# A change to a kernel

A Trainium2 kernel in raw Bass. Each change is traced through the code before it is run; then its result is given, and at the end why.

## The inputs

From the reference program:

~~~python
D_MODEL = 1024
BATCH = 1
SEQ = 256
DEPTH = 2
D_CONV = D_MODEL
CONV_GROUPS = 8
SHORT_CONV_K = 3
D_RNN = D_MODEL
RNN_HEADS = 4
RNN_HEAD_DIM = D_RNN // RNN_HEADS
RNN_CONV_K = 4
LRU_C = 8.0
N_BRANCH = 2
D_FF = 2816
D_IN = 3 * D_CONV + 2 * D_RNN + N_BRANCH * D_MODEL
SPLITS = (D_CONV, 2 * D_CONV, 3 * D_CONV, 3 * D_CONV + D_RNN, 3 * D_CONV + 2 * D_RNN)
ALPHA = (2.0 * DEPTH) ** 0.25
BETA = (8.0 * DEPTH) ** -0.25
LN_EPS = 1e-5
DEPTH_2 = 1
CHUNK = 64
QBLK = 128
EPS = 1e-6
REC_HEADS = 4
REC_DK = 128
REC_DV = 128
REC_W = REC_HEADS * REC_DV
ATT_HEADS = 8
ATT_DH = 64
ATT_W = ATT_HEADS * ATT_DH
IDX_HEADS = 8
IDX_DIM = 64
TOPK_MAX = 256
NUM_BUCKETS = 32
MAX_DISTANCE = 128
N_GROUPS = 4
EXPERTS_PER_GROUP = 4
N_EXPERTS = N_GROUPS * EXPERTS_PER_GROUP
TOP_K_EXPERTS = 2
D_EXPERT = 512
MIX_W = REC_W + ATT_W
D_IN_2 = int(sum(IN_SIZES))
IN_OFFSETS = tuple(int(o) for o in np.cumsum(IN_SIZES)[:-1])
_drawn_inputs = setup_inputs
def setup_inputs(seed=0):
    out = dict(first_inputs(seed))
    for name, value in second_inputs(seed + 1).items():
        if name != "x":
            out[name + "_2"] = value
    return out
def setup_inputs(seed=0):
    import zlib
    import numpy as np
    out = dict(_drawn_inputs(seed))
    spreads = {}
    factors = {'b_merge': 2.964,
     'rg_b': 6.037,
     'norm1_g_2': 3.137,
     'norm2_g_2': 8.0,
     'lb_logits_2': 8.0,
     'rec_out_g_2': 8.0,
     'q_norm_g_2': 8.0,
     'k_norm_g_2': 8.0,
     'idx_k_norm_g_2': 3.952,
     'idx_k_norm_b_2': 4.735,
     'attn_out_g_2': 8.0,
     'b_rg_2': 8.0,
     'b_re_2': 42.444}
    for name, (base, spread) in spreads.items():
        noise = np.random.default_rng([zlib.crc32(name.encode()), seed]).standard_normal(out[name].shape)
        drawn = base * np.exp(spread * noise) if base else spread * noise
        out[name] = __import__('jax').numpy.asarray(drawn.astype(out[name].dtype))
    for name, factor in factors.items():
        out[name] = (out[name] * factor).astype(out[name].dtype)
    return out
~~~

## The kernel

This version passes the check below. Parts that the changes do not touch are left out, as marked.

~~~python
from contextlib import ExitStack
import numpy as np
import concourse.bass as bass
from concourse import mybir
# ... lines 5 to 10 stand in the diff
AX_XY = mybir.AxisListType.XY
P = 128
T = 256
TT = T // P
D = 1024
KD = D // P
DEPTH = 2
D_FF = 2816
FFN_STEPS = D_FF // 256
# ... lines 20 to 23 left out
RING = 3
UNIT = 2048
UNITS_FFN = 3 * FFN_STEPS
# ... lines 27 to 31 left out
UNITS_LAYER = OFF_FFN2 + UNITS_FFN
assert UNITS_LAYER % RING == 0 and UNITS_HALF % RING == 0
# ... lines 34 to 43 stand in the diff
    (name, a) for a in range(2) for name in ("c_gate", "v", "b_gate", "g_a", "g_b")]
# ... lines 45 to 47 left out
ADA_PIECES = 12
# ... lines 49 to 54 left out
A_HEADS = 8
A_DH = 64
LEVELS = 8
HANK = 384
def constants():
# ... lines 60 to 63 left out
    onehot = (bucket[None, :] == np.arange(32)[:, None]).astype(np.float32)
    s, t = np.arange(P)[:, None], np.arange(P)[None, :]
    masks = [s == t] + [(s // (2 * h) == t // (2 * h)) & (s % (2 * h) < h) & (t % (2 * h) >= h)
# ... lines 67 to 73 stand in the diff
    return w[row:row + 256].reshape(2, P, D).transpose(1, 0, 2).reshape(P, UNIT)
def swiglu_units(steps):
    steps = list(steps)
    order = list(steps[0][:2])
    for before, (g, u, _) in zip(steps, steps[1:]):
        order += [g, u, before[2]]
    return order + [steps[-1][2]]
def weight_stream(a):
    units = []
    def ffn(l, f):
        w1, w2 = a["ffn_w1"][l, f], a["ffn_w2"][l, f]
        return swiglu_units((cols(w1, c), cols(w1, D_FF + c), rows(w2, c)) for c in range(0, D_FF, 256))
    for l in range(DEPTH):
        units += ffn(l, 0)
        for hf in range(2):
            rg = a["rg_w"][l][:, 2 * hf:2 * hf + 2].reshape(2, 2, 2, P, 256)
            units += [rg.transpose(3, 0, 1, 2, 4).reshape(P, UNIT) if name == "gates"
                      else cols(a["w_in"][l], PROJ[name] + 256 * (2 * hf + head)) for name, head in HALF]
        w = {"conv": a["w_out_conv"][l], "rnn": a["w_out_rnn"][l]}
        units += [rows(a["w_o"][l], 256 * q) if kind == "wo" else cols(w[kind], 256 * q) for kind, q in MERGE]
# ... lines 94 to 104 stand in the diff
    ctx = ExitStack()
    with ctx:
        def sb(name, shape, dt=F32, scope=ctx):
            return scope.enter_context(nc.sbuf_tensor(name, shape, dt))
        def sem(name):
            return ctx.enter_context(nc.semaphore(name))
        raw = sb("raw", [P, RING, UNIT])
        whi = sb("whi", [P, RING, UNIT], F32R)
        wlo = sb("wlo", [P, RING, UNIT], F32R)
        x = sb("x_sb", [P, TT, D])
        xThi = sb("xThi", [P, KD, T], F32R)
        xTlo = sb("xTlo", [P, KD, T], F32R)
        lnrow = sb("lnrow", [P, 2, D])
        mod = sb("mod", [P, 6 * D])
        eye = sb("eye", [P, P])
        zero_w = sb("zero_w", [P, P], F32R)
        ones = sb("ones", [P, P])
# ... lines 122 to 139 left out
        ps = ctx.enter_context(nc.psum_tensor("ps", [P, 8 * 512], F32))
        def bank(b, a=0, e=512):
            return ps[:, b * 512 + a:b * 512 + e]
        def banks(b, n):
            return ps[:, b * 512:(b + n) * 512]
# ... lines 145 to 148 left out
        ffn_scope = ExitStack()
        sil = sb("sil", [P, 2, T], F32, ffn_scope)
# ... lines 151 to 159 stand in the diff
        xrp = sb("xrp", [P, 2, 3 + T], F32, mix_scope)
# ... lines 161 to 190 left out
        cat = sb("cat", [P, TT, D], F32, b2)
# ... lines 192 to 200 left out
        levels = sb("levels", [P, LEVELS, P], U8, rec_scope)
# ... lines 202 to 215 left out
        pT = qk[:, :, :].rearrange("p k (h t) -> p k h t", h=A_HEADS)
# ... lines 217 to 223 stand in the diff
        rlogT = sb("rlogT", [20, T], F32, route)
# ... lines 225 to 232 stand in the diff
        loaded = [sem(f"loaded{s}") for s in range(RING)]
        hi_done = sem("hi_done")
        lo_done = sem("lo_done")
        used = sem("used")
# ... lines 237 to 245 left out
        y0_done = sem("y0_done")
        silu_done = sem("silu_done")
        hid_done = sem("hid_done")
        hhi_done = sem("hhi_done")
        hlo_done = sem("hlo_done")
        mv_done = sem("mv_done")
        std_done = sem("std_done")
        x_done = sem("x_done")
        xT_ps = sem("xT_ps")
        xThi_done = sem("xThi_done")
        xTlo_done = sem("xTlo_done")
# ... lines 257 to 279 left out
        ev = {name: sem(name) for name in (
            "mod0_ps mod1_ps mod2_ps mod0 mod1 mod2 "
            "gain1_in block2_in gain2_in table_in hank_in router_in rel_out "
            "ss1 std1 ss2 std2 h1_free "
            "cat_rec evac lvl_ready lvl_ps rec_in recv_ps rec_sq rec_ss rec_std "
# ... lines 285 to 292 stand in the diff
        hilo = [xTlo[:, :, :].bitcast(F32), xThi[:, :, :].bitcast(F32)]
        SPAN = [P, T]
        def by_half(m, h):
            return m[:, :, :].rearrange("p a t -> p (a t)").rearrange("p (b two s) -> p b two s", two=2, s=h)
# ... lines 297 to 302 stand in the diff
            return banks(4 - 4 * i, 2 + 2 * i).rearrange("p (h s) -> p h s", s=SPAN[i])
        def prob_banks(i):
            return banks(6 - 2 * i, 2 + 2 * i)
# ... lines 306 to 311 stand in the diff
                    sp.wait_ge(ev["final"], 2 * i + half + 1)
                    sp.dma_start(out[0, i * P:(i + 1) * P, cs], x[:, i, cs]).then_inc(out_done, 16)
            sp.wait_ge(out_done, 16 * 2 * TT)
        def pool_block2(pool):
            pool.wait_ge(rows_free, 3 * DEPTH + 1)
            pool.dma_start(lnrow[:, 0, :], t["norm1_g_2"].partition_broadcast(P)).then_inc(ev["gain1_in"], 16)
# ... lines 318 to 324 left out
            for dst, src in loads:
                pool.dma_start(dst, src).then_inc(ev["block2_in"], 16)
            pool.wait_ge(ev["h1_free"], 1)
            pool.dma_start(lnrow[:, 0, :], t["norm2_g_2"].partition_broadcast(P)).then_inc(ev["gain2_in"], 16)
            pool.dma_start(table[:, 0:HANK], t["c_onehot"]).then_inc(ev["table_in"], 16)
# ... lines 330 to 335 left out
            pool.wait_ge(x_done, 4 * N_CAT + 4)
            pool.dma_start(rw[:, :, 0:4], t["w_rg_2"].rearrange("o (k p) n -> p (o k) n", p=P)).then_inc(ev["router_in"], 16)
# ... lines 338 to 343 stand in the diff
                for c in range(4):
                    last = mm(bank(b + c), ones[:, :], mod[:, r * 2048 + c * 512:r * 2048 + (c + 1) * 512],
                              start=True, stop=True)
                last.then_inc(ev[f"mod{r}_ps"], 1)
            pe.wait_ge(x_done, 12 * DEPTH + 4)
# ... lines 349 to 352 left out
            pe.wait_ge(xTlo_done, 4 * N_H1 + 4)
# ... lines 354 to 448 left out
            pe.wait_ge(xTlo_done, 4 * N_CAT + 4)
# ... lines 450 to 452 left out
            pe.wait_ge(xTlo_done, 4 * N_H2 + 4)
            pe.wait_ge(ev["rw_split"], 1)
            for k in range(KD):
                for j, (w, xp) in enumerate(((rwhi, xThi), (rwhi, xTlo), (rwlo, xThi))):
                    last = mm(ps[0:20, 4 * 512:4 * 512 + T], w[:, k, :], xp[:, k, :], start=k == 0 and j == 0,
                              stop=k == KD - 1 and j == 2)
            last.then_inc(ev["routeT_ps"], 1)
            pe.wait_ge(ev["routeT"], 1)
# ... lines 461 to 496 stand in the diff
                act_fn(spare[:, :], eps[:, 0:1], ACT.Sqrt)
# ... lines 498 to 500 left out
            act_fn(mod[:, 0:2048], banks(4, 4), ACT.Copy).then_inc(ev["mod0"], 1)
            rms_root("1")
            split_xT(N_H1)
            def root(dst, src, count, n, event):
                act_fn(nrm[:, dst, 0:count], nrm[:, src, 0:count], ACT.Sqrt, bias=eps[:, 1:2],
                       scale=1.0 / n).then_inc(ev[event], 1)
            for u in range(16):
                turn(BASE, u)
                src = halves(u % EVAC_HOLD)
# ... lines 510 to 558 left out
            for i in range(TT):
                ins = act_fn(qkT[:, :, i * P:(i + 1) * P], xT_banks(i), ACT.Copy)
            ins.then_inc(ev["qkT"], 1)
            for i in range(TT):
                act.wait_ge(ev[f"lg{i}"], 1)
                for h in range(A_HEADS):
                    c = A_HEADS * i + h
                    ins = act_fn(logits(i)[:, h, :], logits(i)[:, h, :], ACT.Exp, bias=soft[:, 0, c:c + 1],
                                 accum_out=soft[:, 1, c:c + 1])
                ins.then_inc(ev[f"exp{i}"], 1)
                act.wait_ge(ev[f"lg_ps{i}"], 1)
                act_fn(pT[:, 0:i + 1].rearrange("p k h t -> p (k h t)"), prob_banks(i), ACT.Copy).then_inc(ev[f"pT{i}"], 1)
            act.wait_ge(ev["araw"], 2)
            lgf = lg[:, :, :].rearrange("p h s -> p (h s)")
            act_fn(lgf[:, 0:1024].rearrange("p (i c) -> p i c", i=TT), cat[:, :, 512:], ACT.Square).then_inc(ev["att_sq"], 1)
# ... lines 574 to 614 stand in the diff
                v.tensor_scalar(lnrow[:, 1, :], row(mod, r), 1.0, None, ALU.add)
            def head_norms(count, n):
# ... lines 617 to 663 left out
            def select(n):
                b = 4 + 2 * (n % 2)
                v.copy_predicated(amat[:, :, :], levels[:, n:n + 1, :].to_broadcast([P, 2 * HEADS, P]),
                                  banks(b, 2).rearrange("p (m t) -> p m t", t=P))
# ... lines 668 to 811 left out
            for i in range(TT):
                att = cat[:, i, 512:].rearrange("p (h c) -> p h c", c=A_DH)
                v.tensor_tensor(att, att, nrm[:, 2, 8 * i:8 * i + 8].unsqueeze(2).to_broadcast([P, A_HEADS, A_DH]), ALU.mult)
            dve.drain()
# ... lines 816 to 827 stand in the diff
            v.tensor_tensor(lnrow[:, 1, :], lnrow[:, 1, :], lnrow[:, 0, :], ALU.mult)
            for i in range(TT):
# ... lines 830 to 836 stand in the diff
                dve.drain()
# ... lines 838 to 842 left out
            for i in range(TT):
                v.scalar_tensor_tensor(cat[:, i, :], x[:, i, :], rstd[:, i, 0:1], lnrow[:, 1, :], ALU.mult, ALU.mult)
                dve.drain()
# ... lines 846 to 853 stand in the diff
                v.memset(R(seen, seen + 1), 0.0)
# ... lines 855 to 861 left out
            def four(ap):
                return ap.to_broadcast([P, TT, 4])
            dve.wait_ge(ev["route_ps"], 1)
# ... lines 865 to 870 left out
            v.tensor_tensor(R(8, 12), rlog[:, :, 0:4], four(R(0, 1)), ALU.subtract).then_inc(ev["rexp_in"], 1)
# ... lines 872 to 890 left out
            v.tensor_tensor(R(32, 33), R(2, 3), R(1, 2), ALU.subtract).then_inc(ev["rexp2_in"], 1)
# ... lines 892 to 899 stand in the diff
            v.reciprocal(R(3, 4), R(3, 4))
            v.reciprocal(R(33, 34), R(33, 34))
# ... lines 902 to 951 stand in the diff
# ... lines 952 to 955 left out
        block = ctx.enter_context(nc.Block())
# ... lines 957 to 959 left out
        def _(sp):
            def load(rnd, slot):
                sp.wait_ge(lo_done, unit_no(rnd, slot) + 1)
# ... lines 963 to 1007 left out
            def cols_unit(rnd, slot, xh, xl, outs):
                weights_ready(rnd, slot)
                for tile in range(2):
                    for k in range(KD):
                        c = k * 256 + tile * P
                        wh, wl = whi[:, slot, c:c + P], wlo[:, slot, c:c + P]
                        nc.tensor.matmul(outs[tile], wh, xh[:, k, :], start=k == 0, stop=False)
                        nc.tensor.matmul(outs[tile], wh, xl[:, k, :], start=False, stop=False)
                        last = nc.tensor.matmul(outs[tile], wl, xh[:, k, :], start=False, stop=k == KD - 1)
                last.then_inc(used, 1)
# ... lines 1018 to 1052 left out
            def open_sums():
                for b in range(4, 8):
                    nc.tensor.matmul(bank(b), zero_w[:, :], xThi[:, 0:2, :].rearrange("p k t -> p (k t)"),
                                     start=True, stop=False)
# ... lines 1057 to 1127 left out
            def split(rnd, slot, first=False):
                if not first:
                    act.wait_ge(used, unit_no(rnd, slot) - RING + 1)
                act.wait_ge(loaded[slot], rnd * 16 + 16)
                act_fn(whi[:, slot, :], raw[:, slot, :], ACT.Copy).then_inc(hi_done, 1)
            def turn(base, o):
                split(*at(base, o + RING))
# ... lines 1135 to 1140 left out
            def silu(par, base, o):
                act.wait_ge(used, unit_no(*at(base, o)) + 1)
                src = banks(2 * par, 2).rearrange("p (c u t) -> p c u t", u=2, t=T)[:, :, 0, :]
                act_fn(sil[:, :, :], src, ACT.Silu).then_inc(silu_done, 1)
            def hid_hi(par, count):
                act.wait_ge(hid_done, count)
                act_fn(hhi[:, par], hid[:, par], ACT.Copy).then_inc(hhi_done, 1)
# ... lines 1148 to 1262 left out
            def split(rnd, slot):
                dve.wait_ge(hi_done, unit_no(rnd, slot) + 1)
                v.tensor_tensor(wlo[:, slot, :], raw[:, slot, :], whi[:, slot, :].bitcast(F32),
                                ALU.subtract).then_inc(lo_done, 1)
            def turn(base, o):
                split(*at(base, o + RING))
# ... lines 1269 to 1275 left out
            def hidden(par, count):
                dve.wait_ge(silu_done, count)
                up = banks(2 * par, 2).rearrange("p (c u t) -> p c u t", u=2, t=T)[:, :, 1, :]
                v.scalar_tensor_tensor(hid[:, par], sil[:, :, :], 0.5, up, ALU.mult, ALU.mult).then_inc(hid_done, 1)
            def hid_lo(par, count):
                dve.wait_ge(hhi_done, count)
                v.tensor_tensor(hlo[:, par], hid[:, par], hhi[:, par].bitcast(F32), ALU.subtract).then_inc(hlo_done, 1)
# ... lines 1283 to 1531 left out
def kernel(**inputs):
    import concourse.bacc as _bacc
# ... lines 1534 to 1546 stand in the diff
    return r.results[0]["out"]
~~~

## The check

Each version is built for the chip and then run in the instruction-level simulator with its race detector on. The run must end, and the outputs must be finite and agree with the reference within bounds. A version can fail by a data race, a semaphore race, a deadlock, NaN or inf, wrong values, a read of memory that it has not written, or a refusal by the build. The simulator fills memory that was never written with NaN and refuses most reads of bytes that still belong to an earlier tile.

## Change 1, to the kernel above

~~~diff
--- before.py
+++ after.py
@@ -5,6 +5,8 @@
 F32 = mybir.dt.float32
 F32R = mybir.dt.float32r
 U8 = mybir.dt.uint8
+U32 = mybir.dt.uint32
+I32 = mybir.dt.int32
 ALU = mybir.AluOpType
 ACT = mybir.ActivationFunctionType
 AX_X = mybir.AxisListType.X
@@ -34,10 +36,17 @@
 ROUNDS_LAYER = UNITS_LAYER // RING
 ROUND_2 = DEPTH * ROUNDS_LAYER
 EXPERTS = 16
-MOE_STEPS = 2 * EXPERTS
 OFF_WOUT2 = 16
-OFF_MOE = 20
-UNITS = DEPTH * UNITS_LAYER + OFF_MOE + 3 * MOE_STEPS
+UNITS_2 = 20
+UNITS = DEPTH * UNITS_LAYER + UNITS_2
+SLOTS = 128
+EXTRA = (2 * T) // (SLOTS + 1)
+BLOCKS = EXPERTS + EXTRA
+BATCH = 2 * SLOTS
+BATCHES = (BLOCKS + 1) // 2
+RAWS = 6
+SPLITS = 4
+D_EXPERT = 512
 V_SC, V_RC, V_RCB, V_BM, V_RGB, V_A, NVEC = 0, 3, 7, 8, 10, 12, 13
 PROJ = {"x_r": 3 * D, "y_r": 4 * D, "c_gate": D, "v": 2 * D, "b_gate": 0, "g_a": 5 * D, "g_b": 6 * D}
 HALF = [("x_r", 0), ("x_r", 1), ("y_r", 0), ("y_r", 1), ("gates", None)] + [
@@ -67,7 +76,9 @@
                         for h in (1, 2, 4, 8, 16, 32, 64)]
     levels = np.stack(masks, 1).astype(np.float32)
     eye = np.eye(P, dtype=np.float32)
-    return {"c_onehot": onehot, "c_levels": levels, "c_eye": eye, "c_flip": np.ascontiguousarray(eye[::-1])}
+    block = np.repeat(np.arange(BLOCKS, dtype=np.float32), EXPERTS)
+    return {"c_onehot": onehot, "c_levels": levels, "c_eye": eye, "c_flip": np.ascontiguousarray(eye[::-1]),
+            "c_before": (s < t).astype(np.float32), "c_iota": np.arange(BATCH, dtype=np.float32), "c_block": block}
 def cols(w, col):
     return w[:, col:col + 256].reshape(KD, P, 256).transpose(1, 0, 2).reshape(P, UNIT)
 def rows(w, row):
@@ -94,11 +105,19 @@
         units += ffn(l, 1)
     units += [cols(a["w_in_2"][0], c) for c in IN2_COLS]
     units += [rows(a["w_out_2"][0], 256 * q) for q in range(4)]
+    assert len(units) == UNITS
+    def tall(w):
+        return [w[r:r + 512].reshape(4, P, D_EXPERT).transpose(1, 0, 2).reshape(P, UNIT) for r in (0, 512)]
     w1, w3, w2 = a["w1_2"][0], a["w3_2"][0], a["w2_2"][0]
-    units += swiglu_units((cols(w1[e], c), cols(w3[e], c), rows(w2[e], c)) for e in range(EXPERTS) for c in (0, 256))
-    assert len(units) == UNITS
+    experts = [u for e in range(EXPERTS) for u in (*tall(w1[e]), *tall(w3[e]), rows(w2[e], 0), rows(w2[e], 256))]
     ada = a["w_ada_2"][0].reshape(DEPTH, KD // DEPTH, P, ADA_PIECES, 512).transpose(0, 3, 2, 1, 4)
-    return np.stack(units), ada.reshape(DEPTH * ADA_PIECES, P, UNIT)
+    return np.stack(units), np.stack(experts), ada.reshape(DEPTH * ADA_PIECES, P, UNIT)
+def expert_unit(b, j):
+    if j < 4:
+        return j + (6 * b - 2 if b else 0)
+    return 6 * b + (4 + j if b < BLOCKS - 1 else j)
+UNIT_OF = {expert_unit(b, j): (b, j) for b in range(BLOCKS) for j in range(6)}
+assert sorted(UNIT_OF) == list(range(6 * BLOCKS))
 def at(base_round, offset):
     return base_round + offset // RING, offset % RING
 def build(nc, t, out):
@@ -151,9 +170,6 @@
         hid = sb("hid", [P, 2, 2, T], F32, ffn_scope)
         hhi = sb("hhi", [P, 2, 2, T], F32R, ffn_scope)
         hlo = sb("hlo", [P, 2, 2, T], F32R, ffn_scope)
-        moe_scope = ExitStack()
-        cmb = sb("cmb", [P, EXPERTS, T], F32, moe_scope)
-        moe_scope.close()
         ffn_scope.close()
         mix_scope = ExitStack()
         zpad = sb("zpad", [P, 2, 2 + T], F32, mix_scope)
@@ -217,7 +233,7 @@
         att_scope.close()
         b2.close()
         route = ExitStack()
-        sb("below_router", [P, 9216], F32, route)
+        sb("below_router", [P, 8704], F32, route)
         rw = sb("rw", [P, KD, 20], F32, route)
         rwhi = sb("rwhi", [P, KD, 20], F32R, route)
         rwlo = sb("rwlo", [P, KD, 20], F32R, route)
@@ -225,8 +241,35 @@
         rbias = sb("rbias", [P, 20], F32, route)
         rlog = sb("rlog", [P, TT, 20], F32, route)
         rt = sb("rt", [P, TT, 64], F32, route)
-        comb = sb("comb", [P, TT, EXPERTS], F32, route)
+        pick = sb("pick", [P, 3, TT, EXPERTS], F32, route)
+        before = sb("before", [P, P], F32, route)
+        iota = sb("iota", [P, BATCH], F32, route)
+        cblk = sb("cblk", [P, BLOCKS, EXPERTS], F32, route)
+        begun = sb("begun", [P, BLOCKS, EXPERTS], F32, route)
+        counts = sb("counts", [P, 3, EXPERTS], F32, route)
+        place = sb("place", [P, TT, EXPERTS], F32, route)
+        slot = sb("slot", [P, TT, 2], F32, route)
+        slot_i = sb("slot_i", [P, TT, 2], U32, route)
+        emap_f = sb("emap_f", [P, BLOCKS], F32, route)
+        emap = sb("emap", [P, BLOCKS], I32, route)
+        xsel = [sb("xsel_hi", [P, 2, KD, BATCH], F32R, route), sb("xsel_lo", [P, 2, KD, BATCH], F32R, route)]
         route.close()
+        moe = ExitStack()
+        whi3 = sb("whi3", [P, UNIT], F32R, moe)
+        wlo3 = sb("wlo3", [P, UNIT], F32R, moe)
+        raw5 = sb("raw5", [P, UNIT], F32, moe)
+        tests = sb("tests", [P, 2, BATCH], F32, moe)
+        oneh = sb("oneh", [P, 2, TT, BATCH], F32R, moe)
+        hThi = sb("hThi", [P, 4, SLOTS], F32R, moe)
+        hTlo = sb("hTlo", [P, 4, SLOTS], F32R, moe)
+        moe.close()
+        raws = [raw[:, 0, :], raw[:, 1, :], raw[:, 2, :], mod[:, 0:UNIT], mod[:, UNIT:2 * UNIT], raw5[:, :]]
+        splits = [(whi[:, q, :], wlo[:, q, :]) for q in range(RING)] + [(whi3[:, :], wlo3[:, :])]
+        gated = mod[:, 2 * UNIT:2 * UNIT + D_EXPERT]
+        hide = mod[:, 2 * UNIT + D_EXPERT:2 * UNIT + 2 * D_EXPERT]
+        chosen = gated.rearrange("p (i s) -> p i s", i=TT)
+        ybuf = lnrow
+        h2split = [m[:, :, :].rearrange("p k t -> p (k t)").rearrange("p (i d) -> p i d", i=TT) for m in (xThi, xTlo)]
         squares = lnrow[:, 1, :].rearrange("p (b c) -> p b c", b=2)
         table = lnrow[0:32, 1, 512:512 + HANK + A_HEADS]
         relv = lnrow[0:A_HEADS, 1, 512:512 + HANK]
@@ -285,8 +328,13 @@
             "ik_ps ik_mv ik_std ik_norm ikT_ps ikT qk_ss qk_std qk_norm qkT_ps qkT "
             "rel_ps rel sc0_ps sc1_ps relu0 relu1 lg0_ps lg1_ps lg0 lg1 exp0 exp1 lg_ps0 lg_ps1 "
             "pT0 pT1 av0_ps av1_ps araw att_sq att_ss att_std "
-            "rw_hi rw_split routeT_ps routeT route_ps rexp_in rexp rexp2_in rexp2 comb comb_ps comb_a comb_b comb_c final").split()}
+            "rw_hi rw_split routeT_ps routeT route_ps rexp_in rexp rexp2_in rexp2 "
+            "tables_in h2_hi h2_lo picked rank_ps emap slots weighed oneh0 oneh pool_lo "
+            "hT_ps y_left y_right first_w final").split()}
         out_done = sem("out_done")
+        more_in = [sem(f"more_in{q}") for q in range(RING, RAWS)]
+        stored = [sem("stored0"), sem("stored1")]
+        back = [sem("back0"), sem("back1")]
         BASE = ROUND_2
         N_H1, N_CAT, N_H2 = 3 * DEPTH + 1, 3 * DEPTH + 2, 3 * DEPTH + 3
         EVAC_HOLD = 4
@@ -297,6 +345,26 @@
         def row(m, n):
             return m[:, n * D:(n + 1) * D]
         AV_BANK = [6, 0]
+        FFN_DONE = DEPTH * 2 * FFN_STEPS
+        XT_DONE = 4 * (N_H2 + 1)
+        def expert_used(n):
+            return used, UNITS + n
+        def expert_hi_done(p):
+            return hi_done, UNITS + p + 1
+        def expert_loaded(p):
+            q = p % RAWS
+            if q < RING:
+                return loaded[q], 16 * ((UNITS - q + RING - 1) // RING + p // RAWS + 1)
+            return more_in[q - RING], 16 * (p // RAWS + 1)
+        def unit_split(eng, p):
+            if p == 2:
+                eng.wait_ge(ev["pool_lo"], 1)
+            elif p == 3:
+                eng.wait_ge(ev["pool_lo"], 2)
+            else:
+                eng.wait_ge(lo_done, RING + UNITS + (p + 1 if p < 2 else p - 1))
+        def stored_to(b):
+            return 16 * (b // 2 + 1)
         def pos(h):
             return h % 2 * 4 + h // 2
         def spans(i):
@@ -306,6 +374,25 @@
         def logits(i):
             return lnrow[:, 1, :].rearrange("p (h s) -> p h s", s=P) if i == 0 else lg[:, :, :]
         def sp_block2(sp):
+            for p in range(6 * BLOCKS):
+                b, j = UNIT_OF[p]
+                if p < RING:
+                    sp.wait_ge(lo_done, UNITS - (UNITS - 1 - p) % RING + RING)
+                elif p == 3:
+                    sp.wait_ge(ev["h1_free"], 1)
+                elif p == 4:
+                    sp.wait_ge(x_done, 4 * N_H2 + 4)
+                elif p >= RAWS:
+                    unit_split(sp, p - RAWS)
+                if p == 0:
+                    expert = 0
+                elif j == 0:
+                    if b == 1:
+                        sp.wait_ge(ev["emap"], 1)
+                    expert, last = sp.value_load(emap[0:1, b:b + 1], min_val=0, max_val=EXPERTS - 1), expert
+                e = expert if j < 4 or b == BLOCKS - 1 else last
+                src = t["experts"][bass.ds(e * 6 + j, 1), :, :]
+                sp.dma_start(raws[p % RAWS], src.rearrange("o p n -> p (o n)")).then_inc(expert_loaded(p)[0], 16)
             for i in range(TT):
                 for half in range(2):
                     cs = slice(512 * half, 512 * half + 512)
@@ -338,6 +425,44 @@
             pool.dma_start(rw[:, :, 4:20], t["w_re_2"].rearrange("o (k p) n -> p (o k) n", p=P)).then_inc(ev["router_in"], 16)
             pool.dma_start(rbias[:, 0:4], t["b_rg_2"].partition_broadcast(P)).then_inc(ev["router_in"], 16)
             pool.dma_start(rbias[:, 4:20], t["b_re_2"].partition_broadcast(P)).then_inc(ev["router_in"], 16)
+            pool.dma_start(before[:, :], t["c_before"]).then_inc(ev["tables_in"], 16)
+            pool.dma_start(iota[:, :], t["c_iota"].partition_broadcast(P)).then_inc(ev["tables_in"], 16)
+            pool.dma_start(cblk[:, :, :].rearrange("p b e -> p (b e)"), t["c_block"].partition_broadcast(P)).then_inc(
+                ev["tables_in"], 16)
+            g = nc.gpsimd
+            pool.wait_ge(ev["h2_hi"], 1)
+            g.tensor_tensor(h2split[1], cat[:, :, :], h2split[0].bitcast(F32), ALU.subtract).then_inc(ev["h2_lo"], 1)
+            for p in (2, 3):
+                pool.wait_ge(*expert_hi_done(p))
+                g.tensor_tensor(splits[p][1], raws[p], splits[p][0].bitcast(F32), ALU.subtract).then_inc(ev["pool_lo"], 1)
+            def one_hot(c):
+                n = min(BATCH, SLOTS * BLOCKS - BATCH * c)
+                if c >= 2:
+                    pool.wait_ge(xT_ps, XT_DONE + 8 * (c - 1))
+                for i in range(TT):
+                    for j in range(2):
+                        g.tensor_scalar(tests[:, j, 0:n], iota[:, 0:n], float(BATCH * c), slot[:, i, j:j + 1], ALU.add,
+                                        ALU.is_equal)
+                    pool.drain()
+                    ins = g.tensor_tensor(oneh[:, c % 2, i, 0:n], tests[:, 0, 0:n], tests[:, 1, 0:n], ALU.add)
+                    pool.drain()
+                ins.then_inc(ev["oneh"], 1)
+            def store(b):
+                pool.wait_ge(ev["y_left"], b + 1)
+                pool.wait_ge(ev["y_right"], b + 1)
+                pool.dma_start(t["yd"][b * SLOTS:(b + 1) * SLOTS, :], ybuf[:, b % 2, :]).then_inc(stored[b % 2], 16)
+            pool.wait_ge(ev["slots"], 1)
+            one_hot(1)
+            for b in range(BLOCKS):
+                if b % 2 == 1 and b // 2 + 2 < BATCHES:
+                    one_hot(b // 2 + 2)
+                store(b)
+            for b in (BLOCKS - 2, BLOCKS - 1):
+                pool.wait_ge(stored[b % 2], stored_to(b))
+            for i in range(TT):
+                for j in range(2):
+                    pool.indirect_dma_start(raw[:, i, j * D:(j + 1) * D], None, t["yd"],
+                                            bass.IndirectOffsetOnAxis(slot_i[:, i, j:j + 1], 0)).then_inc(back[i], 16)
         def pe_block2(pe, cols_unit, tokens_unit, rows_unit, transpose_x, open_sums):
             mm = nc.tensor.matmul
             def mod_sums(r, b):
@@ -461,36 +586,93 @@
             for i in range(TT):
                 last = nc.tensor.transpose(bank(5, i * 32, i * 32 + 20), rlogT[:, i * P:(i + 1) * P], eye[0:20, 0:20])
             last.then_inc(ev["route_ps"], 1)
-            count = DEPTH * 2 * FFN_STEPS
-            def gate_up(base, o, par):
-                cols_unit(*at(base, o), xThi, xTlo, [bank(2 * par, 0, T), bank(2 * par + 1, 0, T)])
-                cols_unit(*at(base, o + 1), xThi, xTlo, [bank(2 * par, T), bank(2 * par + 1, T)])
-            def spread(experts, b):
-                for j, e in enumerate(experts):
+            pe.wait_ge(ev["picked"], 1)
+            pe.wait_ge(ev["tables_in"], 48)
+            both = pick[:, 2]
+            mm(bank(6, 0, 16), before[:, :], both[:, 0, :], start=True, stop=True)
+            mm(bank(6, 16, 32), before[:, :], both[:, 1, :], start=True, stop=False)
+            mm(bank(6, 16, 32), ones[:, :], both[:, 0, :], start=False, stop=True)
+            mm(bank(6, 32, 48), ones[:, :], both[:, 0, :], start=True, stop=False)
+            mm(bank(6, 32, 48), ones[:, :], both[:, 1, :], start=False, stop=True).then_inc(ev["rank_ps"], 1)
+            def gather(c, group):
+                n = min(BATCH, SLOTS * BLOCKS - BATCH * c)
+                q, pair, part = 8 * c + group, group // 2, group % 2
+                if group == 0:
+                    pe.wait_ge(ev["oneh" if c else "oneh0"], max(c, 1))
+                if q == 1:
+                    pe.wait_ge(ev["h2_lo"], 1)
+                if q >= 3:
+                    pe.wait_ge(xTlo_done if (q - 3) % 2 else xThi_done, XT_DONE + (q - 3) // 2 + 1)
+                for half in range(2):
+                    k = 2 * pair + half
                     for i in range(TT):
-                        c = b * 512 + j * T + i * P
-                        ins = mm(ps[:, c:c + P], comb[:, i, e:e + 1].to_broadcast([P, P]), eye[:, :], start=True, stop=True)
-                return ins
-            gate_up(BASE, OFF_MOE, 0)
-            pe.wait_ge(ev["comb"], 1)
-            spread(range(0, 12), 2).then_inc(ev["comb_ps"], 1)
-            pe.wait_ge(ev["comb_a"], 1)
-            spread(range(12, 16), 2).then_inc(ev["comb_ps"], 1)
-            pe.wait_ge(ev["comb_b"], 1)
-            open_sums()
-            pe.wait_ge(ev["comb_c"], 1)
-            with pe.Fori(0, EXPERTS - 1) as i:
-                for s in range(2):
-                    o = OFF_MOE + 2 + 3 * s
-                    gate_up(BASE + 2 * i, o, 1 - s)
-                    pe.wait_ge(hlo_done, 2 * i + (count + s + 1))
-                    rows_unit(*at(BASE + 2 * i, o + 2), hhi[:, s], hlo[:, s], False, False)
-            o = OFF_MOE + 3 * MOE_STEPS - 4
-            gate_up(BASE, o, 1)
-            pe.wait_ge(hlo_done, count + MOE_STEPS - 1)
-            rows_unit(*at(BASE, o + 2), hhi[:, 0], hlo[:, 0], False, False)
-            pe.wait_ge(hlo_done, count + MOE_STEPS)
-            rows_unit(*at(BASE, o + 3), hhi[:, 1], hlo[:, 1], False, True)
+                        ins = mm(bank(5 + q % 3, half * BATCH, half * BATCH + n), h2split[part][:, i, k * P:(k + 1) * P],
+                                 oneh[:, c % 2, i, 0:n], start=i == 0, stop=i == TT - 1)
+                ins.then_inc(xT_ps, 1)
+            def product(b, j):
+                p = expert_unit(b, j)
+                unit_split(pe, p)
+                wh, wl = splits[p % SPLITS]
+                c, s0 = b // 2 % 2, b % 2 * SLOTS
+                o = bank(j // 2)
+                for r in range(4):
+                    k = 4 * (j % 2) + r
+                    h, lo = (m[:, c, k, s0:s0 + SLOTS] for m in xsel)
+                    rs = slice(r * D_EXPERT, (r + 1) * D_EXPERT)
+                    mm(o, h, wh[:, rs], start=k == 0, stop=False)
+                    mm(o, h, wl[:, rs], start=False, stop=False)
+                    last = mm(o, lo, wh[:, rs], start=False, stop=k == KD - 1)
+                last.then_inc(used, 1)
+            def turn_hidden(b):
+                pe.wait_ge(hid_done, FFN_DONE + b + 1)
+                if b >= 1:
+                    pe.wait_ge(hlo_done, FFN_DONE + b)
+                for f in range(4):
+                    last = nc.tensor.transpose(bank(2, f * P, (f + 1) * P), hide[:, f * P:(f + 1) * P], eye[:, :])
+                last.then_inc(ev["hT_ps"], 1)
+            def outputs(b, j):
+                p = expert_unit(b, j)
+                unit_split(pe, p)
+                if j == 4:
+                    pe.wait_ge(hlo_done, FFN_DONE + b + 1)
+                    if b >= 1:
+                        pe.wait_ge(ev["y_left"], b)
+                        pe.wait_ge(ev["y_right"], b)
+                wh, wl = splits[p % SPLITS]
+                for r in range(2):
+                    f = 2 * (j - 4) + r
+                    for n in range(2):
+                        c = r * D + n * 512
+                        o = bank(3 + n)
+                        mm(o, hThi[:, f, :], wh[:, c:c + 512], start=f == 0, stop=False)
+                        mm(o, hThi[:, f, :], wl[:, c:c + 512], start=False, stop=False)
+                        last = mm(o, hTlo[:, f, :], wh[:, c:c + 512], start=False, stop=f == 3)
+                last.then_inc(used, 1)
+            for group in range(8):
+                gather(0, group)
+            for b in range(BLOCKS + 1):
+                nxt = b // 2 + 1
+                groups = [4 * (b % 2) + n for n in range(4)] if nxt < BATCHES else []
+                if b < BLOCKS:
+                    if b % 2 == 0:
+                        pe.wait_ge(xThi_done, XT_DONE + 4 * (b // 2) + 4)
+                        pe.wait_ge(xTlo_done, XT_DONE + 4 * (b // 2) + 4)
+                    if b >= 1:
+                        pe.wait_ge(silu_done, FFN_DONE + b)
+                    product(b, 0)
+                    product(b, 1)
+                if b >= 1:
+                    turn_hidden(b - 1)
+                if b < BLOCKS:
+                    for group in groups[:2]:
+                        gather(nxt, group)
+                    product(b, 2)
+                    product(b, 3)
+                    for group in groups[2:]:
+                        gather(nxt, group)
+                if b >= 1:
+                    outputs(b - 1, 4)
+                    outputs(b - 1, 5)
         def act_block2(act, turn, split_xT, silu, hid_hi):
             act_fn = nc.scalar.activation
             def rms_root(name):
@@ -574,41 +756,75 @@
             act.wait_ge(ev["att_ss"], 1)
             root(1, 0, 16, A_DH, "att_std")
             split_xT(N_CAT)
-            for q in range(3):
-                turn(BASE, OFF_WOUT2 + q)
-                if q == 1:
-                    act.wait_ge(ev["router_in"], 64)
-                    act_fn(rwhi[:, :, :], rw[:, :, :], ACT.Copy).then_inc(ev["rw_hi"], 1)
+            turn(BASE, OFF_WOUT2)
+            act.wait_ge(ev["router_in"], 64)
+            act_fn(rwhi[:, :, :], rw[:, :, :], ACT.Copy).then_inc(ev["rw_hi"], 1)
             rms_root("2")
             split_xT(N_H2)
-            turn(BASE, OFF_WOUT2 + 3)
+            def expert_hi(p):
+                if p < RING:
+                    act.wait_ge(used, UNITS - (UNITS - 1 - p) % RING)
+                elif p >= SPLITS:
+                    act.wait_ge(*expert_used(p - SPLITS + 1))
+                act.wait_ge(*expert_loaded(p))
+                act_fn(splits[p % SPLITS][0], raws[p % RAWS], ACT.Copy).then_inc(hi_done, 1)
+            expert_hi(0)
             act.wait_ge(ev["routeT_ps"], 1)
             act_fn(rlogT[:, :], ps[0:20, 4 * 512:4 * 512 + T], ACT.Copy).then_inc(ev["routeT"], 1)
+            act_fn(h2split[0], cat[:, :, :], ACT.Copy).then_inc(ev["h2_hi"], 1)
+            for p in range(1, SPLITS):
+                expert_hi(p)
             act.wait_ge(ev["rexp_in"], 1)
             act_fn(rt[:, :, 8:12], rt[:, :, 8:12], ACT.Exp).then_inc(ev["rexp"], 1)
             act.wait_ge(ev["rexp2_in"], 1)
             act_fn(rt[:, :, 32:33], rt[:, :, 32:33], ACT.Exp).then_inc(ev["rexp2"], 1)
-            count = DEPTH * 2 * FFN_STEPS
-            turn(BASE, OFF_MOE)
-            silu(0, BASE, OFF_MOE + 1)
-            act.wait_ge(ev["comb_ps"], 1)
-            act_fn(cmb[:, 0:4, :].rearrange("p e t -> p (e t)"), banks(2, 2), ACT.Copy).then_inc(ev["comb_a"], 1)
-            act.wait_ge(ev["comb_ps"], 2)
-            act_fn(cmb[:, 12:16, :].rearrange("p e t -> p (e t)"), banks(2, 2), ACT.Copy).then_inc(ev["comb_c"], 1)
-            hid_hi(0, count + 1)
-            turn(BASE, OFF_MOE + 1)
-            with act.Fori(0, EXPERTS - 1) as i:
-                for s in range(2):
-                    o, par = OFF_MOE + 2 + 3 * s, 1 - s
-                    turn(BASE + 2 * i, o)
-                    silu(par, BASE + 2 * i, o + 1)
-                    hid_hi(par, 2 * i + (count + s + 2))
-                    turn(BASE + 2 * i, o + 1)
-                    turn(BASE + 2 * i, o + 2)
-            last = UNITS - ROUND_2 * RING
-            turn(BASE, last - 4)
-            silu(1, BASE, last - 3)
-            hid_hi(1, count + MOE_STEPS)
+            def freed(b, j):
+                p = expert_unit(b, j) + SPLITS
+                if p < 6 * BLOCKS:
+                    expert_hi(p)
+            def select(c, pair):
+                n = min(BATCH, SLOTS * BLOCKS - BATCH * c)
+                q = 8 * c + 2 * pair
+                act.wait_ge(xT_ps, XT_DONE + q + 1)
+                if c >= 2 and pair == 0:
+                    act.wait_ge(*expert_used(expert_unit(2 * c - 3, 3) + 1))
+                src = bank(5 + q % 3).rearrange("p (k t) -> p k t", k=2)[:, :, 0:n]
+                act_fn(xsel[0][:, c % 2, 2 * pair:2 * pair + 2, 0:n], src, ACT.Copy).then_inc(xThi_done, 1)
+            for pair in range(4):
+                select(0, pair)
+            for b in range(BLOCKS + 1):
+                nxt = b // 2 + 1
+                pairs = [2 * (b % 2) + n for n in range(2)] if nxt < BATCHES else []
+                if b < BLOCKS:
+                    freed(b, 0)
+                    act.wait_ge(*expert_used(expert_unit(b, 1) + 1))
+                    if b >= 1:
+                        act.wait_ge(hid_done, FFN_DONE + b)
+                    act_fn(gated, bank(0), ACT.Silu).then_inc(silu_done, 1)
+                    freed(b, 1)
+                if b >= 1:
+                    act.wait_ge(ev["hT_ps"], b)
+                    if b >= 2:
+                        act.wait_ge(*expert_used(expert_unit(b - 2, 5) + 1))
+                    act_fn(hThi[:, :, :].rearrange("p f s -> p (f s)"), bank(2), ACT.Copy).then_inc(hhi_done, 1)
+                if b < BLOCKS:
+                    for pair in pairs[:1]:
+                        select(nxt, pair)
+                    freed(b, 2)
+                    freed(b, 3)
+                    for pair in pairs[1:]:
+                        select(nxt, pair)
+                if b >= 1:
+                    freed(b - 1, 4)
+                    act.wait_ge(*expert_used(expert_unit(b - 1, 5) + 1))
+                    if b >= 3:
+                        act.wait_ge(stored[(b - 1) % 2], stored_to(b - 3))
+                    act_fn(ybuf[:, (b - 1) % 2, 0:512], bank(3), ACT.Copy).then_inc(ev["y_left"], 1)
+                    freed(b - 1, 5)
+            act.wait_ge(ev["weighed"], 1)
+            for i in range(TT):
+                act.wait_ge(back[i], 32)
+                act_fn(lnrow[:, i, :], raw[:, i, 0:D], ACT.Identity, scale=rt[:, i, 33:34]).then_inc(ev["first_w"], 1)
         def dve_block2(dve, pieces, turn, split_xT, hid_lo, refine):
             v = nc.vector
             def gain(r):
@@ -816,12 +1032,9 @@
             for i in range(TT):
                 v.tensor_tensor(cat[:, i, 512:], cat[:, i, 512:], outg[:, 512:], ALU.mult).then_inc(x_done, 2)
             split_xT(N_CAT)
-            for q in range(2):
-                turn(BASE, OFF_WOUT2 + q)
-                if q == 1:
-                    dve.wait_ge(ev["rw_hi"], 1)
-                    v.tensor_tensor(rwlo[:, :, :], rw[:, :, :], rwhi[:, :, :].bitcast(F32),
-                                    ALU.subtract).then_inc(ev["rw_split"], 1)
+            turn(BASE, OFF_WOUT2)
+            dve.wait_ge(ev["rw_hi"], 1)
+            v.tensor_tensor(rwlo[:, :, :], rw[:, :, :], rwhi[:, :, :].bitcast(F32), ALU.subtract).then_inc(ev["rw_split"], 1)
             gain(4)
             dve.drain()
             dve.wait_ge(ev["gain2_in"], 16)
@@ -830,7 +1043,7 @@
                 if i == 0:
                     dve.wait_ge(y0_done, 3 * DEPTH + 1)
                 else:
-                    dve.wait_ge(used, ROUND_2 * RING + OFF_MOE)
+                    dve.wait_ge(used, UNITS)
                 v.tensor_tensor(cat[:, i, :], banks(4 + 2 * i, 2), row(mod, 2), ALU.mult)
                 dve.drain()
                 v.tensor_tensor(x[:, i, :], x[:, i, :], cat[:, i, :], ALU.add)
@@ -846,8 +1059,13 @@
                 for cs in pieces(i):
                     v.tensor_tensor(cat[:, i, cs], cat[:, i, cs], row(mod, 3)[:, cs], ALU.add).then_inc(x_done, 2 - i)
             split_xT(N_H2)
-            for q in (2, 3):
-                turn(BASE, OFF_WOUT2 + q)
+            def expert_lo(p):
+                if p >= SPLITS:
+                    dve.wait_ge(*expert_used(p - SPLITS + 1))
+                dve.wait_ge(*expert_hi_done(p))
+                v.tensor_tensor(splits[p % SPLITS][1], raws[p % RAWS], splits[p % SPLITS][0].bitcast(F32),
+                                ALU.subtract).then_inc(lo_done, 1)
+            expert_lo(0)
             def R(a, b):
                 return rt[:, :, a:b]
             def first(eq, seen, dst):
@@ -892,8 +1110,59 @@
             v.tensor_tensor(R(4, 8), R(20, 24), four(R(2, 3)), ALU.is_equal)
             dve.drain()
             first(4, 12, 28)
+            def product_of(dst, which):
+                v.tensor_tensor(dst.rearrange("p i (g j) -> p i g j", j=4), R(16, 20).unsqueeze(3).to_broadcast([P, TT, 4, 4]),
+                                R(which, which + 4).unsqueeze(2).to_broadcast([P, TT, 4, 4]), ALU.mult)
             dve.wait_ge(ev["rexp"], 1)
             v.tensor_reduce(R(3, 4), R(8, 12), AX_X, ALU.add)
+            product_of(pick[:, 0], 24)
+            product_of(pick[:, 1], 28)
+            dve.drain()
+            v.tensor_tensor(pick[:, 2], pick[:, 0], pick[:, 1], ALU.add).then_inc(ev["picked"], 1)
+            dve.wait_ge(ev["rank_ps"], 1)
+            dve.wait_ge(ev["tables_in"], 48)
+            v.tensor_scalar(counts[:, 0, :], bank(6, 32, 48), float(SLOTS), None, ALU.is_gt)
+            dve.drain()
+            v.tensor_tensor_scan(counts[:, 1, :], ones[:, 0:EXPERTS], counts[:, 0, :], 0.0, ALU.mult, ALU.add)
+            v.tensor_tensor(counts[:, 2, :], iota[:, 0:EXPERTS], counts[:, 0, :], ALU.subtract)
+            dve.drain()
+            v.tensor_tensor(counts[:, 2, :], counts[:, 2, :], counts[:, 1, :], ALU.add)
+            dve.drain()
+            v.scalar_tensor_tensor(place[:, :, :], counts[:, 2:3, :].to_broadcast([P, TT, EXPERTS]), float(SLOTS),
+                                   bank(6, 0, 32).rearrange("p (i e) -> p i e", i=TT), ALU.mult, ALU.add)
+            v.tensor_tensor(begun[:, :, :], counts[:, 2:3, :].to_broadcast([P, BLOCKS, EXPERTS]), cblk[:, :, :], ALU.is_le)
+            dve.drain()
+            v.tensor_tensor(pick[:, 0], pick[:, 0], place[:, :, :], ALU.mult)
+            v.tensor_tensor(pick[:, 1], pick[:, 1], place[:, :, :], ALU.mult)
+            v.tensor_reduce(emap_f[:, :], begun[:, :, :], AX_X, ALU.add)
+            dve.drain()
+            for j in range(2):
+                v.tensor_reduce(slot[:, :, j:j + 1], pick[:, j], AX_X, ALU.add)
+            v.tensor_scalar(emap[:, :], emap_f[:, :], -1.0, None, ALU.add).then_inc(ev["emap"], 1)
+            dve.drain()
+            v.tensor_copy(slot_i[:, :, :], slot[:, :, :]).then_inc(ev["slots"], 1)
+            for i in range(TT):
+                v.tensor_scalar(chosen[:, i], iota[:, :], slot[:, i, 0:1], None, ALU.is_equal)
+            dve.drain()
+            dve.wait_ge(ev["h2_lo"], 1)
+            for i in range(TT):
+                ins = v.scalar_tensor_tensor(oneh[:, 0, i, :], iota[:, :], slot[:, i, 1:2], chosen[:, i], ALU.is_equal, ALU.add)
+            ins.then_inc(ev["oneh0"], 1)
+            def freed(b, j):
+                p = expert_unit(b, j) + SPLITS
+                if p < 6 * BLOCKS:
+                    expert_lo(p)
+            def select(c, pair):
+                n = min(BATCH, SLOTS * BLOCKS - BATCH * c)
+                q = 8 * c + 2 * pair + 1
+                dve.wait_ge(xT_ps, XT_DONE + q + 1)
+                if c >= 2 and pair == 0:
+                    dve.wait_ge(*expert_used(expert_unit(2 * c - 3, 3) + 1))
+                src = bank(5 + q % 3).rearrange("p (k t) -> p k t", k=2)[:, :, 0:n]
+                v.tensor_copy(xsel[1][:, c % 2, 2 * pair:2 * pair + 2, 0:n], src).then_inc(xTlo_done, 1)
+            for pair in range(4):
+                select(0, pair)
+            expert_lo(1)
             dve.wait_ge(ev["rexp2"], 1)
             v.tensor_scalar(R(33, 34), R(32, 33), 1.0, None, ALU.add)
             dve.drain()
@@ -902,50 +1171,45 @@
             dve.drain()
             v.tensor_tensor(R(34, 35), R(32, 33), R(33, 34), ALU.mult)
             dve.drain()
-            v.tensor_tensor(R(33, 35), R(33, 35), R(3, 4).to_broadcast([P, TT, 2]), ALU.mult)
-            dve.drain()
-            v.tensor_tensor(R(24, 28), R(24, 28), four(R(33, 34)), ALU.mult)
-            v.tensor_tensor(R(28, 32), R(28, 32), four(R(34, 35)), ALU.mult)
-            dve.drain()
-            v.tensor_tensor(R(24, 28), R(24, 28), R(28, 32), ALU.add)
-            dve.drain()
-            for g in range(4):
-                ins = v.tensor_tensor(comb[:, :, 4 * g:4 * g + 4], R(24, 28), four(R(16 + g, 17 + g)), ALU.mult)
-            ins.then_inc(ev["comb"], 1)
-            count = DEPTH * 2 * FFN_STEPS
-            def hidden(par, expert, n):
-                dve.wait_ge(silu_done, n)
-                v.tensor_tensor(sil[:, :, :], sil[:, :, :], cmb[:, bass.ds(expert, 1), :].to_broadcast([P, 2, T]), ALU.mult)
-                dve.drain()
-                up = banks(2 * par, 2).rearrange("p (c u t) -> p c u t", u=2, t=T)[:, :, 1, :]
-                v.tensor_tensor(hid[:, par], sil[:, :, :], up, ALU.mult).then_inc(hid_done, 1)
-            turn(BASE, OFF_MOE)
-            dve.wait_ge(ev["comb_ps"], 1)
-            v.tensor_copy(cmb[:, 4:12, :].rearrange("p e t -> p (e t)"), banks(4, 4)).then_inc(ev["comb_b"], 1)
-            dve.wait_ge(ev["comb_a"], 1)
-            hidden(0, 0, count + 1)
-            hid_lo(0, count + 1)
-            turn(BASE, OFF_MOE + 1)
-            dve.wait_ge(ev["comb_c"], 1)
-            with dve.Fori(0, EXPERTS - 1) as i:
-                for s in range(2):
-                    o, par = OFF_MOE + 2 + 3 * s, 1 - s
-                    turn(BASE + 2 * i, o)
-                    hidden(par, i + s, 2 * i + (count + s + 2))
-                    hid_lo(par, 2 * i + (count + s + 2))
-                    turn(BASE + 2 * i, o + 1)
-                    turn(BASE + 2 * i, o + 2)
-            turn(BASE, UNITS - ROUND_2 * RING - 4)
-            hidden(1, EXPERTS - 1, count + MOE_STEPS)
-            hid_lo(1, count + MOE_STEPS)
-            for i in range(TT):
-                if i == 0:
-                    dve.wait_ge(y0_done, 3 * DEPTH + 2)
-                else:
-                    dve.wait_ge(used, UNITS)
+            v.tensor_tensor(R(33, 35), R(33, 35), R(3, 4).to_broadcast([P, TT, 2]), ALU.mult).then_inc(ev["weighed"], 1)
+            for b in range(BLOCKS + 1):
+                nxt = b // 2 + 1
+                pairs = [2 * (b % 2) + n for n in range(2)] if nxt < BATCHES else []
+                if b < BLOCKS:
+                    freed(b, 0)
+                    freed(b, 1)
+                if b >= 1:
+                    dve.wait_ge(hhi_done, FFN_DONE + b)
+                    v.tensor_tensor(hTlo[:, :, :].rearrange("p f s -> p (f s)"), bank(2),
+                                    hThi[:, :, :].rearrange("p f s -> p (f s)").bitcast(F32),
+                                    ALU.subtract).then_inc(hlo_done, 1)
+                if b < BLOCKS:
+                    for pair in pairs[:1]:
+                        select(nxt, pair)
+                    freed(b, 2)
+                    dve.wait_ge(*expert_used(expert_unit(b, 3) + 1))
+                    dve.wait_ge(silu_done, FFN_DONE + b + 1)
+                    if b >= 1:
+                        dve.wait_ge(ev["hT_ps"], b)
+                    v.tensor_tensor(hide, gated, bank(1), ALU.mult).then_inc(hid_done, 1)
+                    freed(b, 3)
+                    for pair in pairs[1:]:
+                        select(nxt, pair)
+                if b >= 1:
+                    freed(b - 1, 4)
+                    dve.wait_ge(*expert_used(expert_unit(b - 1, 5) + 1))
+                    if b >= 3:
+                        dve.wait_ge(stored[(b - 1) % 2], stored_to(b - 3))
+                    v.tensor_copy(ybuf[:, (b - 1) % 2, 512:], bank(4)).then_inc(ev["y_right"], 1)
+                    freed(b - 1, 5)
+            for i in range(TT):
+                dve.wait_ge(ev["first_w"], i + 1)
                 for half in range(2):
                     cs = slice(512 * half, 512 * half + 512)
-                    v.tensor_tensor(lnrow[:, i, cs], bank(4 + 2 * i + half), row(mod, 5)[:, cs], ALU.mult)
+                    v.scalar_tensor_tensor(lnrow[:, i, cs], raw[:, i, D + 512 * half:D + 512 * half + 512], rt[:, i, 34:35],
+                                           lnrow[:, i, cs], ALU.mult, ALU.add)
+                    dve.drain()
+                    v.tensor_tensor(lnrow[:, i, cs], lnrow[:, i, cs], row(mod, 5)[:, cs], ALU.mult)
                     dve.drain()
                     v.tensor_tensor(x[:, i, cs], x[:, i, cs], lnrow[:, i, cs], ALU.add).then_inc(ev["final"], 1)
         def proj_bank(name, a):
@@ -1534,13 +1798,14 @@
     from concourse.bass_utils import run_bass_kernel_spmd as _run
     nc = _bacc.Bacc("TRN2", target_bir_lowering=False, num_devices=1)
     arrays = {name: np.ascontiguousarray(inputs[name]) for name in _INS}
-    arrays["stream"], arrays["ada"] = weight_stream(arrays)
+    arrays["stream"], arrays["experts"], arrays["ada"] = weight_stream(arrays)
     for name in STREAMED:
         del arrays[name]
     arrays.update(constants())
     t = {name: nc.dram_tensor(name, a.shape, mybir.dt.from_np(a.dtype), kind="ExternalInput").ap()
          for name, a in arrays.items()}
     t["scratch"] = nc.dram_tensor("scratch", [A_HEADS, HANK], F32).ap()
+    t["yd"] = nc.dram_tensor("yd", [BLOCKS * SLOTS, D], F32).ap()
     out = nc.dram_tensor("out", [1, T, D], F32, kind="ExternalOutput").ap()
     build(nc, t, out)
     r = _run(nc, [arrays], core_ids=[0])
~~~

### Trace

1. The hunks in order.
   - Constants: `UNITS_2 = 20`, SLOTS 128, EXTRA 512//129 = 3, BLOCKS 19, BATCH 256, BATCHES 10, RAWS 6, SPLITS 4.
   - Host data: `experts` (96 units), `c_before`, `c_iota`, `c_block`; `expert_unit` and `UNIT_OF`.
   - SBUF: `cmb` and `comb` go; `below_router` shrinks to 8704 words; routing tables, `xsel` and a `moe` scope come; `mod`, `lnrow`, `xThi`, `xTlo` are aliased.
   - Semaphores: new `ev` names, `more_in`, `stored`, `back`.
   - SP: dynamic expert loads. Pool: low parts, one-hots, stores, indirect gathers. PE: rank, gather, product, transpose, outputs on banks 0 to 7. ACT and DVE: splits, selects, activations, final weighting.

2. Unit order. `expert_unit` gives b=0: 0..3; b=1: 4..7; outputs of b=0: 8, 9; b=2: 10..13; outputs of b=1: 14, 15; b=18: 106..109; outputs of b=17: 110, 111; of b=18: 112, 113. PE issues product(b,0..3), then outputs(b-1,4..5), the same order, so `used >= UNITS+n` means exactly the first n units are done. `freed` on ACT and DVE also runs 4, 5, 6 and so on up to 113.

3. Stream tail. UNITS % 3 = 2, as before (116 % 3 = 2). For p=0 the last stream unit in its slot is UNITS-2, for p=1 UNITS-1, for p=2 UNITS-3. The wait `UNITS - (UNITS - 1 - p) % RING + RING` matches the existing form in which loading unit n waits `lo_done >= n+1`. One `turn(BASE, OFF_WOUT2)` splits offset 19, the last unit, so dropping the other turns leaves nothing unsplit.

4. Split counts. Pool makes the low parts for p=2, 3; DVE the rest. For p=4 the DVE increment is the third, and `unit_split` asks for p-1 = 3. p=5 asks 4. `expert_hi(p)` waits `used >= UNITS+p-3`, so unit p-4 has left split slot p%4. SP reloads raw p%6 after `unit_split(sp, p - RAWS)`; p=8 and p=9 use `pool_lo` 1 and 2. These close.

5. Aliases of `mod`. raws[3] is rows 0 and 1. Does `h1_free` cover the read of row 0? SP reaches p=3 only after the low parts of the last w_out units, which DVE makes after norm 1. raws[4] is rows 2 and 3, guarded by `x_done, 4 * N_H2 + 4`. `gated` and `hide` are columns 4096..5119, row 4, last read by gain(4). Row 5 starts at 5120 and stays intact.

6. Aliases of `xThi`/`xTlo`. ACT writes `h2split[0]` after `routeT_ps`, when PE has read both. Pool writes `h2split[1]` after `h2_hi`. PE group 0 waits `oneh0`, which DVE raises after waiting `h2_lo`, so both parts exist.

7. Does `moe` overwrite `cat` while Pool reads it? The scope is 24576 + 2048 + 4096 + 2048 + 2048 = 34816 bytes = 8704 words, exactly `below_router`. The offset of `cat` lies in left-out lines. DVE's `oneh[:, 0]` write waits `h2_lo`. `whi3` is written by ACT without that wait, so it relies on `cat` being elsewhere. The printed lines do not settle this; it remains a modest risk.

8. Space. Printed base: 4 × 24576 (raw, whi, wlo, mod) + 4 × 8192 (x, xThi, xTlo, lnrow) + 3 × 512 = 132608. Route: 34816 + 1920 + 1024 + 80 + 160 + 512 + 384 + 512 + 1024 + 1216 + 1216 + 192 + 128 + 32 + 152 + 32768 = 76136. The sum is 208744. The Trainium skill's SBUF page puts usable space near 208 KiB, 212992, leaving 4248 bytes for the unseen base buffers. Tight, not shown to overflow.

9. Routing arithmetic. `before[s,t]` is 1 for s<t, so bank 6 gives exclusive ranks; `ones` adds tile 0's counts to tile 1. The three accumulation groups run one after another, so a later start clearing bits harms no open group, in line with the Trainium skill's PSUM page. First block = e - gt[e] + inclusive sum of gt, correct because no count exceeds 256. `begun` counts to 1..16, so `emap` is 0..15, within the value_load bounds. The largest slot is at most 2431, inside `yd`. Does DVE read R(28..32) too soon in `product_of`? The end of `first` is left out, so its last drain cannot be seen.

10. SP register choice. At p=8 `last` is block 0's expert 0; at p=14 `last` is block 1's; at p=112 `b == BLOCKS - 1` picks the current one. Correct.

11. Gather banks 5+q%3. q=3 waits xThi +1 (q=0), q=4 xTlo +1 (q=1), q=11 xThi +5 (q=8). The last batch has n = 128, honoured by one-hot, gather and select alike. select(c,0) for c=2 waits unit 7, the last product of block 1, before refilling xsel half 0. `one_hot(2)` waits 8 gathers, freeing one-hot half 0. PE asks `oneh >= c`, matching Pool's order. The rank in bank 6 was read by DVE before `oneh0`.

12. Banks 0 to 4. product(b,0) waits `silu_done` b; product(b,2) follows turn_hidden(b-1), which waited `hid_done` b for bank 1. Bank 2 is rewritten after `hlo_done`, and DVE reads it only after ACT's `hhi_done`, so the engines never share the bank. outputs waits both `y_left` and `y_right`. hThi waits outputs of b-2; `hide` waits `hT_ps`.

13. Cycle hunt. b=0: ACT hi(4) needs load 4, which needs `emap`; DVE reaches `emap` after ACT's rexp, which precedes hi(4). PE gather(1,0) needs one_hot(1), which Pool issues after `slots`. At b=2 gather(2,0) needs one_hot(2), issued after store(0), whose outputs were issued at b=1. At b=4 one_hot(3) follows store(2), produced at b=3. At b=19 only turn_hidden(18) and outputs(18) remain. No cycle.

14. Stores and return. ACT and DVE refill ybuf for block b-1 after block b-3 is stored: b=3 waits 16. The final waits are 160 for even and 144 for odd blocks, 10 and 9 stores. The DMA page demands the full completion count before a dependent DMA, and this is met before the indirect gathers. `back[i]` is awaited at 32, the full total of two. Each pair fills raw[:, i, 0:2048], whose last units were split long before.

15. Weights and layouts. `tall` puts row k=4*(j%2)+r at column r*512; `rows` puts f=2*(j-4)+r at r*1024; both match PE. Unused slots gather zeros, so every row of `yd` is written and finite. ACT reads rt 33 after `weighed`; DVE reads rt 34 after `first_w`, which follows it. GpSimd operands are all SBUF.

16. Weighing. The riskiest access is the re-read of `yd` through the indirect gathers; `pool.wait_ge(stored[b % 2], stored_to(b))` closes it. What remains open is the unseen offset of `cat`, the drain ending `first`, and 4248 spare bytes. No printed line leads to a failure, so a pass is expected.

Verdict before the run: it passes the check (chance of passing: 77 in 100).

### Result

The version passed the check. It also gave the right result on a Trainium2 chip.

## Why change 1 passed

A near version failed with a semaphore race:

~~~text
SemaphoreRace: Pool (I-1333) increments semaphore 230:oneh from 1 to 2 and is not ordered after PE (I-5197)'s wait for it >= 1, which can be met by DVE (I-10145) (incremented it to 1) and also by this update: on hardware the wait may pass after either.
~~~

From that version to this one:

~~~diff
--- before.py
+++ after.py
@@ -330,5 +330,5 @@
             "pT0 pT1 av0_ps av1_ps araw att_sq att_ss att_std "
             "rw_hi rw_split routeT_ps routeT route_ps rexp_in rexp rexp2_in rexp2 "
-            "tables_in h2_hi h2_lo picked rank_ps emap slots weighed oneh pool_lo "
+            "tables_in h2_hi h2_lo picked rank_ps emap slots weighed oneh0 oneh pool_lo "
             "hT_ps y_left y_right first_w final").split()}
         out_done = sem("out_done")
@@ -599,5 +599,5 @@
                 q, pair, part = 8 * c + group, group // 2, group % 2
                 if group == 0:
-                    pe.wait_ge(ev["oneh"], c + 1)
+                    pe.wait_ge(ev["oneh" if c else "oneh0"], max(c, 1))
                 if q == 1:
                     pe.wait_ge(ev["h2_lo"], 1)
@@ -1148,5 +1148,5 @@
             for i in range(TT):
                 ins = v.scalar_tensor_tensor(oneh[:, 0, i, :], iota[:, :], slot[:, i, 1:2], chosen[:, i], ALU.is_equal, ALU.add)
-            ins.then_inc(ev["oneh"], 1)
+            ins.then_inc(ev["oneh0"], 1)
             def freed(b, j):
                 p = expert_unit(b, j) + SPLITS
~~~

The easiest place to break is the hand-over of the one-hot tiles, because they have two makers. DVE writes `oneh[:, 0, i, :]` for batch 0. Pool's `one_hot(1)` writes half 1 after only `pool.wait_ge(ev["slots"], 1)`. DVE raises `slots` before it waits for `h2_lo` and writes half 0, so nothing orders Pool's first increment after DVE's.

In the near version both raised `oneh`, and PE waited `pe.wait_ge(ev["oneh"], c + 1)`. For batch 0 that is >= 1, which either maker can satisfy. The message names exactly this: PE (I-5197)'s wait for >= 1, DVE (I-10145) raising it to 1, and Pool (I-1333) raising it from 1 to 2 unordered with the wait. Had Pool come first, `gather(0, 0)` could have read half 0 before DVE filled it.

Here DVE raises `oneh0`, Pool alone raises `oneh`, and PE waits `ev["oneh" if c else "oneh0"], max(c, 1)`. Batch 0 is met only by DVE, and batch c only by Pool's c-th increment. The deciding rule comes from the message: a wait must not be satisfiable by an increment that it did not count and that is ordered neither after it nor after the increments that it counted.

The trace in hindsight. The forecast was right. Step 11 came nearest the deciding place with "PE asks `oneh >= c`, matching Pool's order", and step 6 used `oneh0` for batch 0. Neither asked whether a second engine could meet the same wait, so the separation of the two semaphores was never named as the protection. Step 16 instead ranked the re-read of `yd` as the riskiest access. Steps 7, 8 and 9 rested on left-out lines: the offset of `cat`, the unseen base buffers and the end of `first`. The run shows that the build fits and that the simulator found no race there. The correct result on the chip agrees, though one run does not prove every ordering.

To carry over. When two engines produce successive buffers for one consumer, list every engine that increments each awaited semaphore. Where an increment that a wait does not count is ordered neither after that wait nor after the increments that it counts, check that each producer has its own semaphore and that the consumer's counts are rebased to it.
